# A change to a kernel

A Trainium2 kernel in raw Bass. Each change is traced through the code before it is run; then its result is given, and at the end why.

## The inputs

From the reference program:

~~~python
D_MODEL = 1024
BATCH = 1
SEQ = 128
DEPTH = 2
DEC_BATCH = 1
DEC_SEQ = 2048
PAST_LEN = 256
GRID_W = 64
N_MIXERS = 2
N_ATTN_LAYERS = (DEPTH + 1) // 2
N_MLSTM_LAYERS = DEPTH // 2
HEAD_DIM = 64
N_HEADS = D_MODEL // HEAD_DIM
N_KV_HEADS = N_HEADS // 4
GROUP = N_HEADS // N_KV_HEADS
WINDOW = 128
QBLK = 128
KWIN = QBLK + 2 * WINDOW
ROPE_BASE = 10000.0
ATTN_Q_DIM = N_HEADS * HEAD_DIM
ATTN_KV_DIM = N_KV_HEADS * HEAD_DIM
ATTN_IN_DIM = 2 * ATTN_Q_DIM + 2 * ATTN_KV_DIM
M_HEADS = 8
M_HD = D_MODEL // M_HEADS
M_DIM = M_HEADS * M_HD
M_CHUNK = 64
M_IN_DIM = 5 * M_DIM + 4 * M_HEADS
EPS = 1e-6
kernel_name = 'hybrid_dit_swa_mlstm_step'
_drawn_inputs = setup_inputs
def setup_inputs(seed: int = 0) -> dict:
    key = jax.random.key(seed)
    ks = jax.random.split(key, 24)
    def nrm(k, shape, s):
        return s * jax.random.normal(k, shape, dtype=jnp.float32)
    D = D_MODEL
    i_bias = nrm(ks[19], (N_MLSTM_LAYERS, 2, M_HEADS), 0.1)
    f_bias = 3.0 + nrm(ks[20], (N_MLSTM_LAYERS, 2, M_HEADS), 0.5)
    b_gates = jnp.stack([i_bias[:, 0], f_bias[:, 0], i_bias[:, 1], f_bias[:, 1]], axis=1).reshape(N_MLSTM_LAYERS, 4 * M_HEADS)
    return {
        'x_prompt': nrm(ks[0], (BATCH, SEQ, D), 1.0),
        'x_sample': nrm(ks[1], (DEC_BATCH, DEC_SEQ, D), 1.0),
        'cache_k': nrm(ks[2], (DEC_BATCH, N_ATTN_LAYERS, PAST_LEN, N_KV_HEADS, HEAD_DIM), 1.0),
        'cache_v': nrm(ks[3], (DEC_BATCH, N_ATTN_LAYERS, PAST_LEN, N_KV_HEADS, HEAD_DIM), 1.0),
        'state_C': nrm(ks[4], (DEC_BATCH, N_MLSTM_LAYERS, 2, M_HEADS, M_HD, M_HD), 0.5),
        'state_n': nrm(ks[5], (DEC_BATCH, N_MLSTM_LAYERS, 2, M_HEADS, M_HD), 0.5),
        'state_m': nrm(ks[6], (DEC_BATCH, N_MLSTM_LAYERS, 2, M_HEADS), 0.5),
        'c': nrm(ks[7], (DEC_BATCH, D), 1.0),
        'c_ctx': nrm(ks[8], (D,), 1.0),
        'attn_norm_w': 1.0 + nrm(ks[9], (N_ATTN_LAYERS, D), 0.02),
        'attn_ada_w': nrm(ks[10], (N_ATTN_LAYERS, D, 3 * D), 0.5 * D ** -0.5),
        'attn_ada_b': nrm(ks[11], (N_ATTN_LAYERS, 3 * D), 0.02),
        'attn_w_in': nrm(ks[12], (N_ATTN_LAYERS, D, ATTN_IN_DIM), D ** -0.5),
        'attn_sink': nrm(ks[13], (N_ATTN_LAYERS, N_HEADS), 0.5),
        'attn_w_out': nrm(ks[14], (N_ATTN_LAYERS, ATTN_Q_DIM, D), ATTN_Q_DIM ** -0.5),
        'mlstm_norm_w': 1.0 + nrm(ks[15], (N_MLSTM_LAYERS, D), 0.02),
        'mlstm_ada_w': nrm(ks[16], (N_MLSTM_LAYERS, D, 3 * D), 0.5 * D ** -0.5),
        'mlstm_ada_b': nrm(ks[17], (N_MLSTM_LAYERS, 3 * D), 0.02),
        'mlstm_w_in': nrm(ks[18], (N_MLSTM_LAYERS, D, M_IN_DIM), D ** -0.5),
        'mlstm_b_gates': b_gates,
        'mlstm_w_out': nrm(ks[21], (N_MLSTM_LAYERS, M_DIM, D), M_DIM ** -0.5),
        'final_norm_w': 1.0 + nrm(ks[22], (D,), 0.02),
    }
def setup_inputs(seed=0):
    import zlib
    import numpy as np
    out = dict(_drawn_inputs(seed))
    spreads = {}
    factors = {'state_m': 11.548,
     'attn_norm_w': 2.898,
     'attn_sink': 64.0,
     'final_norm_w': 21.443,
     'cache_k': 8.0,
     'cache_v': 8.0,
     'state_C': 3.294,
     'state_n': 3.922}
    for name, (base, spread) in spreads.items():
        noise = np.random.default_rng([zlib.crc32(name.encode()), seed]).standard_normal(out[name].shape)
        drawn = base * np.exp(spread * noise) if base else spread * noise
        out[name] = __import__('jax').numpy.asarray(drawn.astype(out[name].dtype))
    for name, factor in factors.items():
        out[name] = (out[name] * factor).astype(out[name].dtype)
    return out
~~~

## The kernel

This version passes the check below. Parts that the changes do not touch are left out, as marked.

~~~python
from contextlib import ExitStack
import concourse.bass as bass
from concourse import mybir
F32 = mybir.dt.float32
F32R = mybir.dt.float32r
BF16 = mybir.dt.bfloat16
ALU = mybir.AluOpType
ACT = mybir.ActivationFunctionType
AX = mybir.AxisListType
ds = bass.ds
P = 128
D = 1024
KT = D // P
SAMPLE = 2048
NS = SAMPLE // P
CTX = NS
NT = NS + 1
T = NT * P
PAST = 256
HD = 64
# ... lines 21 to 27 left out
NG = len(GROUPS)
KPAD = PAST
KLAT = KPAD + P
KREQ = KLAT + SAMPLE + P
KCOLS = KREQ + P
VT_LAT = KLAT // P
VT_REQ = KREQ // P
VTILES = KCOLS // P
# ... lines 36 to 51 left out
def at(n):
    return n + 1
def settle(E, eng):
    eng.sem_inc(E.s_tick, 1)
class NormTranspose:
    def __init__(self, E, ctx, layer, src, src_ready):
        nc = E.nc
        self.E, self.layer, self.src, self.src_ready = E, layer, src, src_ready
        sb = lambda n, s, d=F32: ctx.enter_context(nc.sbuf_tensor(f"{n}{layer}", s, d))
        sem = lambda n: E.semaphore(f"{n}{layer}")
# ... lines 62 to 75 left out
        self.bank = [E.bank[4:6], E.bank[6:8]]
# ... lines 77 to 82 left out
    def act_stats(self, eng, n, j):
        self.src_ready(eng, n, j)
        eng.wait_ge(self.s_tp, free(n))
        eng.activation(self.xn[j][:, :], self.src[j][:, :], ACT.Square,
                       accum_out=self.ss[:, j:j + 1]).then_inc(self.s_sq, 1)
        eng.wait_ge(self.s_sq, over(n))
        eng.wait_ge(self.s_rs, free(n))
        eng.activation(self.std[:, j:j + 1], self.ss[:, j:j + 1], ACT.Sqrt,
                       bias=self.E.eps[:, 0:1], scale=1.0 / D).then_inc(self.s_std, 1)
# ... lines 92 to 100 left out
    def pe_transpose(self, eng, n, j):
# ... lines 102 to 104 left out
        for k in range(KT):
            out = self.bank[j][k // 4][:, (k % 4) * P:(k % 4 + 1) * P]
            last = eng.transpose(out, self.xn[j][:, k * P:(k + 1) * P], self.E.ident[:, :])
        last.then_inc(self.s_tp, 1)
    def act_modulate(self, eng, n, j, cond):
        E, l = self.E, self.layer
        eng.wait_ge(self.s_tp, over(n))
        eng.wait_ge(self.s_lo, free(n))
        for k in range(4):
            last = eng.activation(self.htmp[j][:, k, :], self.bank[j][0][:, k * P:(k + 1) * P],
                                  ACT.Identity, bias=E.hshift[:, l, cond, k:k + 1],
                                  scale=E.hscale[:, l, cond, k:k + 1])
        last.then_inc(self.s_ha, 1)
    def dve_modulate(self, eng, n, j, cond):
        E, l = self.E, self.layer
        eng.wait_ge(self.s_tp, over(n))
        for k in range(4, KT):
            last = eng.tensor_scalar(self.htmp[j][:, k, :], self.bank[j][1][:, (k - 4) * P:(k - 3) * P],
# ... lines 123 to 134 left out
def phase_pre(E):
    nc = E.nc
    with ExitStack() as ctx:
        sb = lambda n, s, d=F32: ctx.enter_context(nc.sbuf_tensor(n, s, d))
        sem = lambda n: E.semaphore(n)
# ... lines 140 to 166 left out
        with nc.Block() as block:
# ... lines 168 to 305 left out
            def _(pe):
                pe.sem_inc(N.s_tp, 2)
                pe.wait_ge(s_const, 96)
                pe.transpose(vecps[:, 0:48], vecrows[:, :], E.ident[0:48, 0:48]).then_inc(s_vec, 1)
                pe.wait_ge(s_ck, 64)
                for t in range(2):
                    for h in range(NKV):
                        ins = pe.transpose(E.bank[4 + t][:, h * P:(h + 1) * P],
                                           ckr[:, t, h, :, :].rearrange("p r d -> p (r d)"), E.ident[:, :])
                    ins.then_inc(s_ckt, 1)
                pe.wait_ge(s_silu, 7)
                def turn(n):
                    layer, c = n // 6, n % 6
                    pe.wait_ge(s_row, n + 1)
                    if layer == 1:
                        pe.wait_ge(s_mod, 1)
                    for b in range(4):
                        at0 = ((c % 2) * 4 + b) * 33
                        ins = pe.transpose(modps[c // 2][:, at0:at0 + 33], mod_rows[c % 2][:, b * P:(b + 1) * P],
                                           E.ident[0:33, 0:33])
                    ins.then_inc(s_turned, 1)
                for n in range(12):
# ... lines 328 to 335 left out
                    if 1 <= c <= 4:
                        turn(n - 1)
                pe.wait_ge(s_ckc, 1)
                pair_loop(pe, lambda n, j, i, last: N.pe_transpose(pe, n, j))
class Projection:
    def __init__(self, E, ctx, tag, blocks_per_iter):
        nc = E.nc
        self.E, self.B = E, blocks_per_iter
        sb = lambda n, s, d=F32: ctx.enter_context(nc.sbuf_tensor(f"{tag}_{n}", s, d))
        sem = lambda n: E.semaphore(f"{tag}_{n}")
# ... lines 346 to 353 left out
    def sp_load(self, sp, n, pieces):
        sp.wait_ge(self.s_lo, at(n * 2))
        settle(self.E, sp)
        for c0, src in pieces:
            w = src.shape[-1]
            sp.dma_start(self.raw[:, :, c0:c0 + w], src).then_inc(self.s_raw, 16)
    def pool_hi(self, pool, n, loads):
        pool.wait_ge(self.s_raw, at(loads * 16))
        for half in range(2):
# ... lines 363 to 366 left out
            settle(self.E, pool)
            k = slice(4 * half, 4 * half + 4)
            pool.tensor_copy(self.hi[:, k, :], self.raw[:, k, :]).then_inc(self.s_hi, 1)
    def act_hi(self, act, n, loads):
        act.wait_ge(self.s_raw, at(loads * 16))
        for half in range(2):
# ... lines 373 to 376 left out
            k = slice(4 * half, 4 * half + 4)
            act.copy(self.hi[:, k, :], self.raw[:, k, :]).then_inc(self.s_hi, 1)
    def dve_lo(self, dve, n):
        for half in range(2):
            dve.wait_ge(self.s_hi, at(n * 2 + half + 1))
            k = slice(4 * half, 4 * half + 4)
            dve.tensor_tensor(self.lo[:, k, :], self.raw[:, k, :], self.hi[:, k, :],
                              ALU.subtract).then_inc(self.s_lo, 1)
    def pe_unit(self, pe, n, g, bank):
        E = self.E
        t0, t1 = GROUPS[g]
        tok = slice(t0 * P, t1 * P)
# ... lines 389 to 398 left out
def phase_attn(E):
    nc = E.nc
    SWAP = [(p + 16) % 32 for p in range(32)]
    with ExitStack() as ctx:
# ... lines 403 to 416 stand in the diff
        negm = sb("negm", [P, 2, 2])
        rsum = sb("rsum", [P, 2, 2])
# ... lines 419 to 425 stand in the diff
        (s_shuf, s_cos, s_rope, s_gth, s_release, s_kdup, s_vT, s_vS, s_kvo, s_kvst, s_ckl, s_cvl,
         s_const, s_pad, s_sin) = (sem(x) for x in (
# ... lines 428 to 438 stand in the diff
        ROPES = 3 * NG
        def kv_columns(kv):
            return [(0, w_in[:, :, ds(kv * HD + 2 * D, HD)]), (HD, w_in[:, :, ds(kv * HD + (2 * D + NKV * HD), HD)])]
# ... lines 442 to 447 stand in the diff
            return t0 * P, lat * P, (t1 - t0) * P - lat * P
        E.start_at_one()
        with nc.Block() as block:
            @block.sync
            def _(sp):
                sp.dma_start(sink[:, :], E.a["attn_sink"].partition_broadcast(P)).then_inc(s_const, 16)
                J.sp_load(sp, 0, kv_columns(0))
                def head(kv, last):
                    rope = 0
                    def load_weights(m):
                        col = (0 if kinds[m] == "q" else D) + (m - 1) // 2 * P
                        J.sp_load(sp, kv * 5 + m, [(0, w_in[:, :, ds(kv * (2 * P) + col, P)])])
                    for m, kind in enumerate(kinds):
                        if m < 4:
                            load_weights(m + 1)
                        if kind == "kv":
                            sp.wait_ge(s_S, at(kv * (2 * NU)))
                            settle(E, sp)
                            with nc.allow_non_contiguous_dma(reason="rows of one head"):
# ... lines 467 to 474 stand in the diff
                                b = rope % 2
                                if rope >= 2:
                                    sp.wait_ge(s_rope, at(kv * ROPES + rope - 1))
                                else:
# ... lines 479 to 481 left out
                        if kind == "kv":
                            sp.wait_ge(s_kvo, at(kv * 2 + 2))
                            settle(E, sp)
                            with nc.allow_non_contiguous_dma(reason="rows of one head"):
                                sp.dma_start(E.new_k[:, ds(kv * HD, HD)], kvout[:, 0, :]).then_inc(s_kvst, 16)
                                sp.dma_start(E.new_v[:, ds(kv * HD, HD)], kvout[:, 1, :]).then_inc(s_kvst, 16)
                        if kind == "g":
                            sub = m // 2 - 1
                            if sub == 1 and not last:
                                J.sp_load(sp, kv * 5 + 5, kv_columns(kv + 1))
                            sp.wait_ge(s_og, at(kv * (2 * NT) + (sub + 1) * NT))
                            sp.dma_start(E.ogT_dram[ds(kv * 2 + sub, 1), :, :].rearrange("a p t -> (a p) t"), gT[:, :]).then_inc(s_ogst, 16)
                all_heads(sp, NKV, head)
                sp.wait_ge(s_ogst, at(16 * 2 * NKV))
                sp.wait_ge(s_kvst, at(32 * NKV))
            @block.gpsimd
# ... lines 498 to 505 stand in the diff
                    for m, kind in enumerate(kinds):
# ... lines 507 to 520 stand in the diff
                        rows, dst, off = (HD, kT, KLAT) if kind == "kv" else (P, qT, 0)
                        for g in range(NG):
                            t0, wl, wc = lat_ctx(g)
                            b = rope % 2
                            if g == NG - 1:
# ... lines 526 to 528 left out
                            prod = pool.tensor_tensor(shuf[b][0:rows, 0:wl], shuf[b][0:rows, 0:wl],
                                                      cs[b][0:rows, 1, 0:wl], ALU.mult)
                            prod.then_inc(s_sin, 1)
                            pool.wait_ge(s_sin, at(kv * ROPES + rope + 1))
                            o = dst[0:rows, off + t0:off + t0 + wl]
                            pool.tensor_tensor(o, o, shuf[b][0:rows, 0:wl], ALU.add).then_inc(s_rope, 1)
# ... lines 535 to 537 left out
            def _(act):
                act.wait_ge(s_const, at(16))
                act.mul(nsink[:, :], sink[:, :], -1.0).then_inc(s_const, 1)
                with act.Fori(0, NKV) as kv:
                    for g in range(NG):
# ... lines 543 to 546 left out
                        ins = act.copy(kT[HD:P, KLAT + t0:KLAT + t0 + wl], kT[0:HD, KLAT + t0:KLAT + t0 + wl])
                        if wc:
                            act.copy(kT[HD:P, KREQ:KREQ + P], kT[0:HD, KREQ:KREQ + P]).then_inc(s_kdup, 1)
                        else:
                            ins.then_inc(s_kdup, 1)
                    act.wait_ge(s_pv, at(kv * (2 * NT)))
                    for r, (a, z) in enumerate(VGROUPS):
# ... lines 554 to 564 stand in the diff
                    act.copy(kvout[:, 0, :], E.bank[7][:, 0:HD]).then_inc(s_kvo, 1)
                    act.copy(kvout[:, 1, :], E.bank[6][:, 0:HD]).then_inc(s_kvo, 1)
                    for sub in range(2):
                        for g in range(NG):
                            t0, t1 = GROUPS[g]
# ... lines 570 to 572 left out
                            act.wait_ge(J.s_unit, at(kv * (5 * NG) + u + 1))
                            act.wait_ge(s_release, at(kv * (5 * NG) + u - 1))
                            act.activation(gth[e][:, 0:w], E.bank[u % 4][:, 0:w], ACT.Tanh, scale=0.5).then_inc(s_gth, 1)
                        base = kv * (2 * NU) + sub * NU
                        bbase = kv * (2 * NT) + sub * NT
# ... lines 578 to 607 stand in the diff
                def rope_unit(kv, rope, u, rows, dst, off, req, g):
                    t0, wl, wc = lat_ctx(g)
                    b = rope % 2
                    bank = E.bank[u % 4]
                    dve.wait_ge(J.s_unit, at(kv * (5 * NG) + u + 1))
                    dve.wait_ge(s_rope, at(kv * ROPES + (rope - 1 if rope >= 2 else 0)))
                    settle(E, dve)
                    dve.stream_shuffle(shuf[b][0:rows, 0:wl], bank[0:rows, 0:wl], SWAP).then_inc(s_shuf, 1)
                    dve.wait_ge(s_cs[b], at(kv * (16 * (8 - b)) + 16 * (rope // 2 + 1)))
                    ins = dve.tensor_tensor(dst[0:rows, off + t0:off + t0 + wl], bank[0:rows, 0:wl],
                                            cs[b][0:rows, 0, 0:wl], ALU.mult)
                    ins.then_inc(s_cos, 1)
                    if wc:
                        ins = dve.tensor_copy(dst[0:rows, req:req + P], bank[0:rows, wl:wl + P])
                    return ins
                J.dve_lo(dve, 0)
                def head(kv, last):
                    rope = 0
                    for m, kind in enumerate(kinds):
                        for g in range(NG):
# ... lines 628 to 630 left out
                            tok = slice(t0 * P, t1 * P)
                            if g == NG - 1 and m < 4:
                                J.dve_lo(dve, kv * 5 + m + 1)
                            if kind == "kv":
                                if g == 0:
                                    dve.wait_ge(s_ogst, at(kv * 32))
                                    dve.wait_ge(s_S, at(kv * (2 * NU)))
                                rope_unit(kv, rope, u, HD, kT, KLAT, KREQ, g)
                                dve.tensor_copy(gT[HD:P, tok], E.bank[u % 4][HD:P, 0:w]).then_inc(s_release, 1)
                                rope += 1
                            elif kind == "q":
                                if g == 0 and m == 3:
                                    dve.wait_ge(s_S, at(kv * (2 * NU) + NU))
                                ins = rope_unit(kv, rope, u, P, qT, 0, CTX * P, g)
                                if lat_ctx(g)[2]:
                                    ins.then_inc(s_release, 1)
                                else:
                                    dve.wait_ge(s_cos, at(kv * ROPES + rope + 1))
                                    dve.sem_inc(s_release, 1)
                                rope += 1
                            else:
# ... lines 652 to 654 left out
                                if g == 0 and m == 4:
                                    dve.wait_ge(s_ogst, at(kv * 32 + 16))
                                dve.wait_ge(s_gth, at(kv * (2 * NG) + (m // 2 - 1) * NG + g + 1))
                                dve.scalar_tensor_tensor(gT[:, tok], gth[e][:, 0:w], 1.0, E.bank[u % 4][:, 0:w],
                                                         ALU.add, ALU.mult).then_inc(s_release, 1)
# ... lines 660 to 662 left out
                        base = kv * (2 * NU) + sub * NU
                        bbase = kv * (2 * NT) + sub * NT
                        def softmax_max(w):
                            b, hh = w // 2, w % 2
                            head = kv * 4 + (2 * sub + hh)
                            dve.wait_ge(s_S, at(base + w + 1))
                            dve.tensor_reduce(mx[:, w % 2:w % 2 + 1], scores_of(w), AX.X, ALU.max).then_inc(s_mx, 1)
                            dve.wait_ge(s_mx, at(base + w + 1))
                            dve.wait_ge(s_p, at(base + (2 * b - 2 if b >= 2 else 0)))
                            dve.wait_ge(s_sarg, at(bbase + (b - 1 if b >= 2 else 0)))
                            dve.tensor_scalar(negm[:, b % 2, hh:hh + 1], mx[:, w % 2:w % 2 + 1], -(HD ** -0.5),
                                              nsink[:, ds(head, 1)], ALU.mult, ALU.min).then_inc(s_nm, 1)
                            if hh == 1:
                                dve.wait_ge(s_nm, at(base + w + 1))
# ... lines 677 to 715 stand in the diff
            def _(pe):
                pe.wait_ge(s_pad, at(4))
                with pe.Fori(0, NKV) as kv:
                    for m, kind in enumerate(kinds):
                        for g in range(NG):
# ... lines 721 to 723 left out
                            if u < 4 and m == 0:
                                pe.wait_ge(s_p, at(kv * (2 * NU)))
                            if m == 3:
                                pe.wait_ge(s_p, at(kv * (2 * NU) + NU))
                            J.pe_unit(pe, kv * 5 + m, g, E.bank[u % 4])
# ... lines 729 to 736 stand in the diff
                                    ins = pe.transpose(E.bank[4 + r][:, (t - a) * HD:(t - a + 1) * HD],
                                                       gT[HD:P, t * P:(t + 1) * P], E.ident[HD:P, HD:P])
                                ins.then_inc(s_vT, 1)
                            pe.wait_ge(s_kdup, at(kv * NG + NG))
                            pe.transpose(E.bank[7][:, 0:P], kT[:, KREQ:KREQ + P], E.ident[:, :]).then_inc(s_vT, 1)
# ... lines 742 to 744 left out
                        base = kv * (2 * NU) + sub * NU
                        bbase = kv * (2 * NT) + sub * NT
                        pe.wait_ge(s_rope, at(kv * ROPES + NG * (2 + sub)))
                        pe.wait_ge(s_release, at(kv * (5 * NG) + NG * (m + 1)))
                        if sub == 0:
                            pe.wait_ge(s_kdup, at(kv * NG + NG))
# ... lines 751 to 800 stand in the diff
    with ExitStack() as ctx:
        sb = lambda n, s, d=F32: ctx.enter_context(nc.sbuf_tensor(f"{n}_out{layer}", s, d))
        sem = lambda n: E.semaphore(f"{n}_out{layer}")
        w = sb("w", [P, KT, D])
        og = [sb(f"og{j}", [P, KT, P]) for j in range(2)]
# ... lines 806 to 811 left out
        s_og = [sem(f"og_loaded{j}") for j in range(2)]
# ... lines 813 to 830 left out
        def split_hi(act, n, j, i):
            act.wait_ge(s_og[j], i * 16 + 16)
            act.wait_ge(s_y, free(n))
            act.copy(og_hi[j][:, :, :], og[j][:, :, :]).then_inc(s_oghi, 1)
# ... lines 835 to 839 left out
        with nc.Block() as block:
            @block.sync
            def _(sp):
# ... lines 843 to 845 left out
                for s in s_st:
                    sp.sem_inc(s, 1)
                def tile(n, j, i, last):
                    sp.wait_ge(s_oglo if last_layer else s_y, free(n))
                    settle(E, sp)
                    with nc.allow_non_contiguous_dma(reason="512-byte rows"):
                        sp.dma_start(og[j][:, :, :], E.ogT_dram[:, :, ds(n * P, P)].rearrange("k p t -> p k t")).then_inc(s_og[j], 16)
                    sp.wait_ge(x_read, free(n))
                    settle(E, sp)
                    sp.wait_ge(s_st[j], i * 16 + 1)
                    settle(E, sp)
                    if last_layer:
                        src = E.x1_dram[ds(n * P, P), :]
                    else:
                        src = E.a["x_prompt"][0] if last else E.x_tile(n)
                    sp.dma_start(xb[j][:, :], src).then_inc(s_x[j], 16)
                    if last:
# ... lines 863 to 868 left out
            def _(pool):
                pool.sem_inc(s_x1, 2)
                if not last_layer:
                    pool.sem_inc(N.s_hi, 2)
                def tile(n, j, i, last):
# ... lines 874 to 880 left out
            def _(act):
                for half in range(2):
                    k = slice(4 * half, 4 * half + 4)
                    act.dma_start(w[:, k, :], w_out.rearrange("(k p) m -> p k m", p=P)[:, k, :]).then_inc(s_w[half], 16)
                if last_layer:
                    for s in (s_sq, s_std, s_oghi):
                        act.sem_inc(s, 2)
                    for k in range(KT):
                        if k % 4 == 0:
                            act.wait_ge(s_w[k // 4], 16)
                        act.copy(w_hi[:, k, :], w[:, k, :]).then_inc(s_whi, 1)
# ... lines 892 to 895 left out
                def tile(n, j, i, last):
# ... lines 897 to 899 left out
                    if not last_layer:
                        act.dma_start(E.x1_dram[ds(n * P, P), :], xb[j][:, :]).then_inc(s_st[j], 16)
# ... lines 902 to 906 left out
                    act.activation(y[j][:, :], xb[j][:, :], ACT.Square, accum_out=ss[:, j:j + 1]).then_inc(s_sq, 1)
                    act.wait_ge(s_sq, over(n))
                    act.wait_ge(s_rs, free(n))
                    act.activation(std[:, j:j + 1], ss[:, j:j + 1], ACT.Sqrt, bias=E.eps[:, 0:1],
                                   scale=1.0 / D).then_inc(s_std, 1)
# ... lines 912 to 987 left out
ROWS = 64
# ... lines 989 to 991 left out
def phase_gates(E):
    nc = E.nc
    with ExitStack() as ctx:
        sb = lambda n, s, d=F32: ctx.enter_context(nc.sbuf_tensor(f"gt_{n}", s, d))
        sem = lambda n: E.semaphore(f"gt_{n}")
        raw, w_hi, w_lo = sb("w", [P, KT, P]), sb("w_hi", [P, KT, P], F32R), sb("w_lo", [P, KT, P], F32R)
        bias = sb("bias", [P, 1])
# ... lines 999 to 1006 left out
        with nc.Block() as block:
            @block.sync
            def _(sp):
                sp.dma_start(E.causal[:, :, :], E.a["causal_mask"]).then_inc(s_m0, 16)
                sp.wait_ge(s_zero, 4)
                with nc.allow_non_contiguous_dma(reason="gate columns and short vectors"):
# ... lines 1013 to 1023 left out
                    rows = E.rows_dram.rearrange("h c q t -> q h c t")
# ... lines 1025 to 1069 left out
            def _(act):
                act.wait_ge(s_w, 128)
                for g, (t0, t1) in enumerate(GROUPS):
# ... lines 1073 to 1075 left out
                    act.activation(nat4[:, 0:(t1 - t0) * P], E.bank[g][:, 0:(t1 - t0) * P], ACT.Identity,
                                   bias=bias[:, 0:1]).then_inc(s_nat, 1)
# ... lines 1078 to 1092 left out
            def _(dve):
# ... lines 1094 to 1145 left out
                for q in range(3):
                    dve.wait_ge(s_tr, q + 1)
                    for x in range(3):
                        n = min(8, NT - 8 * x)
                        src = E.bank[(3 * q + x) % 8][:, 0:n * ROWS].rearrange("p (c d y) -> p c d y", d=2, y=32)
                        ins = dve.tensor_copy(E.cols[:, 8 * x:8 * x + n, q, :, :], src[:, :, :, 0:MH])
                    ins.then_inc(s_col, 1)
def phase_mlstm(E):
# ... lines 1154 to 1156 left out
    with ExitStack() as ctx:
        sb = lambda n, s, d=F32: ctx.enter_context(nc.sbuf_tensor(f"m_{n}", s, d))
        sem = lambda n: E.semaphore(f"m_{n}")
        kT, qT, gT = sb("kT", [P, T]), sb("qT", [P, T]), sb("gT", [P, T])
# ... lines 1161 to 1168 left out
        den = [sb(f"den{j}", [P, 2]) for j in range(2)]
# ... lines 1170 to 1179 left out
        (s_E, s_qw, s_W, s_S, s_P, s_num, s_den, s_rec, s_part, s_hm, s_hT, s_og, s_ogst) = (sem(x) for x in (
            "exponent", "q_weighted", "weights", "scores", "products", "num_done", "den", "recip", "part",
            "h_ready", "h_turned", "gated", "stored"))
# ... lines 1183 to 1185 left out
        NU = 5 * NG
# ... lines 1187 to 1192 left out
        with nc.Block() as block:
# ... lines 1194 to 1245 left out
            def _(act):
                with act.Fori(0, MH) as h:
                    def evac(u):
# ... lines 1249 to 1251 left out
                        src = E.bank[u % 4][:, 0:w]
# ... lines 1253 to 1294 left out
                    for s in range(NT + 1):
# ... lines 1296 to 1300 left out
                        if c >= 0:
                            act.wait_ge(s_rec, at(h * NT + c + 1))
                            act.wait_ge(s_hm, at(h * NT + max(c - 1, 0)))
                            act.activation(part[c % 2][:, :], num_bank(c)[:, 0:MHD], ACT.Copy,
                                           scale=rec[c % 2][:, 0:1]).then_inc(s_part, 1)
# ... lines 1306 to 1456 left out
def build(nc, a, outs):
    E = Env()
    E.nc, E.a = nc, a
    (E.out_prompt, E.out_sample, new_k, new_v, E.new_C, E.new_n, E.new_m) = outs
    E.out_prompt = E.out_prompt[0]
    E.out_sample = E.out_sample[0]
    E.new_k = new_k[0, 0].rearrange("s h d -> s (h d)")
    E.new_v = new_v[0, 0].rearrange("s h d -> s (h d)")
    E.cache_v = a["cache_v"][0, 0].rearrange("(t p) h d -> p t (h d)", p=P)
    E.x_tile = lambda n: a["x_sample"][0, ds(n * P, P), :] if not isinstance(n, int) else a["x_sample"][0, n * P:(n + 1) * P, :]
    dram = lambda n, s: nc.dram_tensor(n, s, F32, kind="Internal").ap()
    E.gates_dram = dram("gate_rows", [2, 2, D])
    E.ckt_dram = dram("cached_keys_turned", [P, NKV * PAST])
    E.ogT_dram = dram("gated_output", [KT, P, T])
    E.x1_dram = dram("layer0_output", [T, D])
    E.rows_dram = dram("gate_rows_mlstm", [MH, NT, 4, P])
    E.decay_dram = dram("decays", [2, MH, NT])
    with ExitStack() as ctx:
        sb = lambda n, s, d=F32: ctx.enter_context(nc.sbuf_tensor(n, s, d))
        E.s_tick = ctx.enter_context(nc.semaphore("tick"))
# ... lines 1477 to 1480 left out
        E.semaphore = semaphore
# ... lines 1482 to 1485 left out
        E.start_at_one = start_at_one
# ... lines 1487 to 1491 left out
        E.PS = ctx.enter_context(nc.psum_tensor("psum", [P, 8, 512], F32))
        E.bank = [E.PS[:, b, :] for b in range(8)]
        E.ident = sb("ident", [P, P])
        E.eps = sb("eps", [P, 1])
        E.one = sb("one", [P, 1])
        E.hscale = sb("hscale", [P, 2, 2, KT])
        E.hshift = sb("hshift", [P, 2, 2, KT])
        with ExitStack() as c1:
            E.h_hi = c1.enter_context(nc.sbuf_tensor("h_hi", [P, KT, T], F32R))
            E.h_lo = c1.enter_context(nc.sbuf_tensor("h_lo", [P, KT, T], F32R))
            with ExitStack() as c2:
                E.wmask = c2.enter_context(nc.sbuf_tensor("wmask", [P, 3, 3 * P], BF16))
                E.identb = c2.enter_context(nc.sbuf_tensor("identb", [P, P], BF16))
# ... lines 1505 to 1553 left out
~~~

## The check

Each version is built for the chip and then run in the instruction-level simulator with its race detector on. The run must end, and the outputs must be finite and agree with the reference within bounds. A version can fail by a data race, a semaphore race, a deadlock, NaN or inf, wrong values, a read of memory that it has not written, or a refusal by the build. The simulator fills memory that was never written with NaN and refuses most reads of bytes that still belong to an earlier tile. The race detector takes semaphore waits and drains, with what follows from them, as order. Queue order serves between TensorE's matmuls and transposes, except in the row-tile case below; on another engine it does not order a compute instruction's write after an earlier compute instruction's read, whatever the distance. It also counts as data races, when nothing orders them, two engines on one PSUM bank and 32-partition quadrant, reads included; two matmuls from different row tiles of one tiling mode into one bank and quadrant; and two Pool instructions in which different Q7 cores both read or both write the same 16 partitions, the cores being counted from each operand's start partition. A wait on an engine's compute instruction covers its earlier compute instructions. Most reads of SBUF or PSUM bytes last written under another tensor's name are refused, padding included.

## Change 1, to the kernel above

~~~diff
--- before.py
+++ after.py
@@ -403,14 +403,14 @@
         sb = lambda n, s, d=F32: ctx.enter_context(nc.sbuf_tensor(n, s, d))
         sem = lambda n: E.semaphore(n)
         kT = sb("kT", [P, KCOLS])
-        vS = sb("vS", [P, VTILES, 2, HD])
+        vS = sb("vS", [P, VTILES, HD])
         qT = sb("qT", [P, T])
         gT = sb("gT", [P, T])
         cs = [sb(f"cs{b}", [P, 2, 512]) for b in range(2)]
         shuf = [sb(f"shuf{b}", [P, 512]) for b in range(2)]
         prob = [sb(f"prob{b}", [P, 640]) for b in range(4)]
         gth = prob[0:2]
-        probT = [sb(f"probT{b}", [P, 5, 2, P]) for b in range(2)]
+        probT = [sb(f"probT{b}", [P, 2, 5, P]) for b in range(2)]
         sink = sb("sink", [P, NHEAD])
         nsink = sb("nsink", [P, NHEAD])
         mx = sb("mx", [P, 2])
@@ -419,7 +419,7 @@
         sarg = sb("sarg", [P, 2, 2])
         esink = sb("esink", [P, 2, 2])
         den = sb("den", [P, 2, 2])
-        rden = sb("rden", [P, 2, 2])
+        rden = sb("rden", [P, 2, 2, HD])
         kvout = sb("kvout", [P, 2, HD])
         J = Projection(E, ctx, "attn", 5)
         s_cs = [sem(f"rotary_loaded{b}") for b in range(2)]
@@ -428,11 +428,10 @@
             "shuffled", "times_cos", "rotated", "gate_tanh", "proj_bank_free", "k_doubled",
             "v_turned", "v_stored", "kv_out_ready", "kv_out_stored", "cached_k_loaded", "cached_v_loaded",
             "sink_loaded", "pads_zero", "times_sin"))
-        s_pTc2 = sem("probsT_last_ready")
-        (s_S, s_mx, s_nm, s_p, s_pn, s_pT, s_pTc, s_pv, s_sarg, s_es, s_den, s_rd, s_og, s_ogst) = (
-            sem(x) for x in ("scores", "row_max", "neg_max", "probs", "probs_normalised", "probs_turned",
-                             "probsT_ready", "pv_done", "sink_minus_max", "sink_exp", "denominator", "recip_den",
-                             "o_gated", "o_stored"))
+        (s_S, s_mx, s_nm, s_p, s_pT, s_pTA, s_pTB, s_pv, s_sarg, s_es, s_den, s_rd, s_R, s_gr, s_og, s_ogst) = (
+            sem(x) for x in ("scores", "row_max", "neg_max", "probs", "probs_turned", "probsT_first_ready",
+                             "probsT_second_ready", "pv_done", "sink_minus_max", "sink_exp", "denominator", "recip_den",
+                             "recip_spread", "gate_over_den", "o_gated", "o_stored"))
         w_in = E.a["attn_w_in"][0].rearrange("(k p) m -> p k m", p=P)
         NU = 2 * NT
         kinds = ["kv", "q", "g", "q", "g"]
@@ -442,6 +441,7 @@
         def scores_of(w):
             pair = E.PS[:, 2 * (w % 2):2 * (w % 2) + 2, :].rearrange("p a n -> p (a n)")
             return pair[:, 256:896] if w // 2 < CTX else pair[:, 512:512 + P]
+        weighted, spread = E.bank[6][:, 0:P], E.bank[6][:, P:2 * P]
         def lat_ctx(g):
             t0, t1 = GROUPS[g]
             lat = min(t1, NS) - t0
@@ -467,8 +467,7 @@
                                 sp.dma_start(kT[:, 0:PAST], E.ckt_dram[:, ds(kv * PAST, PAST)]).then_inc(s_ckl, 16)
                                 sp.wait_ge(s_pv, at(kv * (2 * NT)))
                                 settle(E, sp)
-                                for copy in range(2):
-                                    sp.dma_start(vS[:, 0:2, copy, :], E.cache_v[:, :, ds(kv * HD, HD)]).then_inc(s_cvl, 16)
+                                sp.dma_start(vS[:, 0:2, :], E.cache_v[:, :, ds(kv * HD, HD)]).then_inc(s_cvl, 16)
                         if kind != "g":
                             for g in range(NG):
                                 t0, wl, wc = lat_ctx(g)
@@ -498,8 +497,8 @@
             def _(pool):
                 pool.memset(kT[:, KPAD:KPAD + P], 0.0).then_inc(s_pad, 1)
                 pool.memset(kT[:, KREQ - P:KREQ], 0.0).then_inc(s_pad, 1)
-                pool.memset(vS[:, KPAD // P, :, :], 0.0).then_inc(s_pad, 1)
-                pool.memset(vS[:, KREQ // P - 1, :, :], 0.0).then_inc(s_pad, 1)
+                pool.memset(vS[:, KPAD // P, :], 0.0).then_inc(s_pad, 1)
+                pool.memset(vS[:, KREQ // P - 1, :], 0.0).then_inc(s_pad, 1)
                 J.pool_hi(pool, 0, 2)
                 def head(kv, last):
                     rope = 0
@@ -507,14 +506,6 @@
                         if kind == "g":
                             if m < 4:
                                 J.pool_hi(pool, kv * 5 + m + 1, kv * 6 + m + 3)
-                            base = kv * (2 * NU) + (m // 2 - 1) * NU
-                            bbase = kv * (2 * NT) + (m // 2 - 1) * NT
-                            for w in range(NU):
-                                b, hh = w // 2, w % 2
-                                pool.wait_ge(s_rd, at(bbase + b + 1))
-                                settle(E, pool)
-                                x = prob[w % 4][:, 0:(640 if b < CTX else P)]
-                                pool.tensor_scalar(x, x, rden[:, b % 2, hh:hh + 1], None, ALU.mult).then_inc(s_pn, 1)
                             if m == 4 and not last:
                                 J.pool_hi(pool, kv * 5 + 5, kv * 6 + 8)
                             continue
@@ -554,11 +545,10 @@
                         act.wait_ge(s_vT, at(kv * 4 + r + 1))
                         n_lat = min(z, NS) - a
                         src = E.bank[4 + r][:, 0:(z - a) * HD].rearrange("p (t d) -> p t d", d=HD)
-                        twice = lambda x, n: x.unsqueeze(2).to_broadcast([P, n, 2, HD])
                         if n_lat:
-                            ins = act.copy(vS[:, VT_LAT + a:VT_LAT + a + n_lat, :, :], twice(src[:, 0:n_lat, :], n_lat))
+                            ins = act.copy(vS[:, VT_LAT + a:VT_LAT + a + n_lat, :], src[:, 0:n_lat, :])
                         if z > NS:
-                            ins = act.copy(vS[:, VT_REQ:VT_REQ + 1, :, :], twice(src[:, CTX - a:CTX - a + 1, :], 1))
+                            ins = act.copy(vS[:, VT_REQ:VT_REQ + 1, :], src[:, CTX - a:CTX - a + 1, :])
                         ins.then_inc(s_vS, 1)
                     act.wait_ge(s_kvst, at(kv * 32))
                     act.wait_ge(s_vT, at(kv * 4 + 4))
@@ -578,30 +568,30 @@
                         def sink_exp(b):
                             act.wait_ge(s_sarg, at(bbase + b + 1))
                             act.activation(esink[:, b % 2, :], sarg[:, b % 2, :], ACT.Exp).then_inc(s_es, 1)
-                        def pT_copy(w):
-                            b, hh = w // 2, w % 2
-                            act.wait_ge(s_pT, at(base + w + 1))
+                        def turned_second(b):
+                            act.wait_ge(s_pT, at(base + 2 * b + 2))
+                            act.wait_ge(s_pv, at(bbase + (b - 1 if b >= 2 else 0)))
+                            n = 4 if b < CTX else 1
+                            ins = act.copy(probT[b % 2][:, 1, 0:n, :],
+                                           E.bank[5][:, 0:n * P].rearrange("p (t q) -> p t q", t=n))
                             if b < CTX:
-                                act.wait_ge(s_pv, at(bbase + (b - 1 if b >= 2 else 0)))
-                                act.copy(probT[b % 2][:, 3:5, hh, :],
-                                         E.bank[5][:, 0:2 * P].rearrange("p (t q) -> p t q", t=2)).then_inc(s_pTc2, 1)
-                            else:
-                                act.sem_inc(s_pTc2, 1)
-                        for s in range(NU + 3):
-                            if s < NU:
-                                w = s
-                                b, hh = w // 2, w % 2
-                                act.wait_ge(s_nm, at(base + w + 1))
-                                act.wait_ge(s_pT, at(base + (w - 3 if w >= 4 else 0)))
-                                act.wait_ge(s_den, at(bbase + (b - 1 if b >= 2 else 0)))
-                                n = 640 if b < CTX else P
-                                act.activation(prob[w % 4][:, 0:n], scores_of(w), ACT.Exp,
-                                               bias=negm[:, b % 2, hh:hh + 1], scale=HD ** -0.5,
-                                               accum_out=rsum[:, b % 2, hh:hh + 1]).then_inc(s_p, 1)
-                                if hh == 1:
-                                    sink_exp(b)
-                            if s >= 3:
-                                pT_copy(s - 3)
+                                ins = act.copy(probT[b % 2][:, :, 4, :],
+                                               E.bank[7][:, 0:2 * P].rearrange("p (h q) -> p h q", h=2))
+                            ins.then_inc(s_pTB, 1)
+                        for s in range(NT + 1):
+                            if s < NT:
+                                b, n = s, 640 if s < CTX else P
+                                for hh in range(2):
+                                    w = 2 * b + hh
+                                    act.wait_ge(s_nm, at(base + w + 1))
+                                    act.wait_ge(s_pT, at(base + (w - 3 if w >= 4 else 0)))
+                                    act.wait_ge(s_den, at(bbase + (b - 1 if b >= 2 else 0)))
+                                    act.activation(prob[w % 4][:, 0:n], scores_of(w), ACT.Exp,
+                                                   bias=negm[:, b % 2, hh:hh + 1], scale=HD ** -0.5,
+                                                   accum_out=rsum[:, b % 2, hh:hh + 1]).then_inc(s_p, 1)
+                                sink_exp(b)
+                            if s >= 1:
+                                turned_second(s - 1)
             @block.vector
             def _(dve):
                 dve.wait_ge(s_const, at(17))
@@ -677,39 +667,38 @@
                                 dve.wait_ge(s_es, at(bbase + (b - 1 if b >= 2 else 0)))
                                 dve.tensor_tensor(sarg[:, b % 2, :], negm[:, b % 2, :],
                                                   sink[:, ds(kv * 4 + 2 * sub, 2)], ALU.add).then_inc(s_sarg, 1)
-                        def pT_copy(w):
-                            b, hh = w // 2, w % 2
-                            dve.wait_ge(s_pT, at(base + w + 1))
+                        def turned_first(b):
+                            dve.wait_ge(s_pT, at(base + 2 * b + 1))
                             dve.wait_ge(s_pv, at(bbase + (b - 1 if b >= 2 else 0)))
-                            n = 3 if b < CTX else 1
-                            dve.tensor_copy(probT[b % 2][:, 0:n, hh, :],
-                                            E.bank[4][:, 0:n * P].rearrange("p (t q) -> p t q", t=n)).then_inc(s_pTc, 1)
+                            n = 4 if b < CTX else 1
+                            dve.tensor_copy(probT[b % 2][:, 0, 0:n, :],
+                                            E.bank[4][:, 0:n * P].rearrange("p (t q) -> p t q", t=n)).then_inc(s_pTA, 1)
                         def denominators(b):
                             p = b % 2
                             dve.wait_ge(s_p, at(base + 2 * b + 2))
                             dve.wait_ge(s_es, at(bbase + b + 1))
                             dve.tensor_tensor(den[:, p, :], rsum[:, p, :], esink[:, p, :], ALU.add).then_inc(s_den, 1)
                             dve.wait_ge(s_den, at(bbase + b + 1))
-                            dve.wait_ge(s_pn, at(base + (2 * b - 2 if b >= 2 else 0)))
-                            dve.reciprocal(rden[:, p, :], den[:, p, :]).then_inc(s_rd, 1)
+                            dve.wait_ge(s_R, at(bbase + (b - 1 if b >= 2 else 0)))
+                            dve.reciprocal(rden[:, p, :, :], den[:, p, :].unsqueeze(2).to_broadcast([P, 2, HD])).then_inc(s_rd, 1)
                         def gate(b):
+                            g = gT[:, b * P:(b + 1) * P]
+                            dve.wait_ge(s_R, at(bbase + b + 1))
+                            dve.scalar_tensor_tensor(g, spread, 0.5, g, ALU.mult, ALU.mult).then_inc(s_gr, 1)
                             dve.wait_ge(s_pv, at(bbase + b + 1))
-                            for hh in range(2):
-                                g = gT[HD * hh:HD * hh + HD, b * P:(b + 1) * P]
-                                ins = dve.scalar_tensor_tensor(
-                                    g, E.bank[6 + b % 2][HD * hh:HD * hh + HD, hh * P:(hh + 1) * P], 0.5, g,
-                                    ALU.mult, ALU.mult)
-                            ins.then_inc(s_og, 1)
-                        for s in range(NU + 5):
-                            if s < NU:
-                                softmax_max(s)
-                            if s >= 2 and s % 2 == 0 and (s - 2) // 2 < NT:
-                                denominators((s - 2) // 2)
-                            if 3 <= s < NU + 3:
-                                pT_copy(s - 3)
-                            if s >= 6 and s % 2 == 0:
-                                gate((s - 6) // 2)
-                            if s == NU + 3 and m == 4 and not last:
+                            dve.wait_ge(s_gr, at(bbase + b + 1))
+                            dve.tensor_tensor(g, weighted, g, ALU.mult).then_inc(s_og, 1)
+                        for s in range(NT + 2):
+                            if 1 <= s < NT + 1:
+                                denominators(s - 1)
+                            if s < NT:
+                                softmax_max(2 * s)
+                                softmax_max(2 * s + 1)
+                            if 1 <= s < NT + 1:
+                                turned_first(s - 1)
+                            if s >= 2:
+                                gate(s - 2)
+                            if s == NT and m == 4 and not last:
                                 J.dve_lo(dve, kv * 5 + 5)
                 all_heads(dve, NKV, head)
             @block.tensor
@@ -729,8 +718,8 @@
                         if kind == "kv":
                             pe.wait_ge(s_release, at(kv * (5 * NG) + NG))
                             pe.wait_ge(s_og, at(kv * (2 * NT)))
-                            pe.wait_ge(s_pTc, at(kv * (2 * NU)))
-                            pe.wait_ge(s_pTc2, at(kv * (2 * NU)))
+                            pe.wait_ge(s_pTA, at(kv * (2 * NT)))
+                            pe.wait_ge(s_pTB, at(kv * (2 * NT)))
                             settle(E, pe)
                             for r, (a, z) in enumerate(VGROUPS):
                                 for t in range(a, z):
@@ -751,50 +740,56 @@
                             pe.wait_ge(s_vS, at(kv * 3 + 3))
                             pe.wait_ge(s_kvo, at(kv * 2 + 2))
                             pe.wait_ge(s_ckl, at(kv * 16 + 16))
-                            pe.wait_ge(s_cvl, at(kv * 32 + 32))
-                        def scores(w):
-                            b, hh = w // 2, w % 2
-                            if w >= 2:
-                                pe.wait_ge(s_p, at(base + w - 1))
-                            r = slice(HD * hh, HD * hh + HD)
-                            q = qT[r, b * P:(b + 1) * P]
-                            s0, s1 = E.bank[2 * (w % 2)], E.bank[2 * (w % 2) + 1]
+                            pe.wait_ge(s_cvl, at(kv * 16 + 16))
+                        def scores(b):
+                            if b >= 1:
+                                pe.wait_ge(s_p, at(base + 2 * b))
+                            rows = [slice(HD * hh, HD * hh + HD) for hh in range(2)]
+                            q = [qT[r, b * P:(b + 1) * P] for r in rows]
                             if b == CTX:
-                                pe.matmul(s1[:, 0:P], q, kT[r, KREQ:KREQ + P], start=True, stop=True).then_inc(s_S, 1)
+                                for hh, r in enumerate(rows):
+                                    pe.matmul(E.bank[2 * hh + 1][:, 0:P], q[hh], kT[r, KREQ:KREQ + P],
+                                              start=True, stop=True).then_inc(s_S, 1)
                                 return
                             mask = 0 if b == 0 else 2 if b == NS - 1 else 1
                             k0 = KLAT + (b - 1) * P
-                            pe.matmul(s0[:, 256:512], q, kT[r, 0:PAST], start=True, stop=True)
-                            pe.matmul(s1[:, 0:3 * P], q, kT[r, k0:k0 + 3 * P], start=True, stop=False)
-                            pe.matmul(s1[:, 0:3 * P], E.identb[:, :], E.wmask[:, mask, :], start=False,
-                                      stop=True).then_inc(s_S, 1)
-                        def turn(w):
-                            b = w // 2
-                            pe.wait_ge(s_pn, at(base + w + 1))
-                            if w >= 1:
-                                pe.wait_ge(s_pTc, at(base + w))
-                                pe.wait_ge(s_pTc2, at(base + w))
-                            for t in range(5 if b < CTX else 1):
-                                out = E.bank[4 + t // 3][:, (t % 3) * P:(t % 3 + 1) * P]
-                                ins = pe.transpose(out, prob[w % 4][:, t * P:(t + 1) * P], E.ident[:, :])
-                            ins.then_inc(s_pT, 1)
+                            for hh, r in enumerate(rows):
+                                pe.matmul(E.bank[2 * hh][:, 256:512], q[hh], kT[r, 0:PAST], start=True, stop=True)
+                            for hh, r in enumerate(rows):
+                                pe.matmul(E.bank[2 * hh + 1][:, 0:3 * P], q[hh], kT[r, k0:k0 + 3 * P], start=True, stop=False)
+                            for hh in range(2):
+                                pe.matmul(E.bank[2 * hh + 1][:, 0:3 * P], E.identb[:, :], E.wmask[:, mask, :], start=False,
+                                          stop=True).then_inc(s_S, 1)
+                        def turn(b):
+                            pe.wait_ge(s_pTA, at(bbase + b))
+                            pe.wait_ge(s_pTB, at(bbase + b))
+                            for hh in range(2):
+                                w = 2 * b + hh
+                                pe.wait_ge(s_p, at(base + w + 1))
+                                for t in range(5 if b < CTX else 1):
+                                    out = E.bank[4 + hh][:, t * P:(t + 1) * P] if t < 4 else E.bank[7][:, hh * P:(hh + 1) * P]
+                                    ins = pe.transpose(out, prob[w % 4][:, t * P:(t + 1) * P], E.ident[:, :])
+                                ins.then_inc(s_pT, 1)
                         def pv(b):
-                            pe.wait_ge(s_pTc, at(base + 2 * b + 2))
-                            pe.wait_ge(s_pTc2, at(base + 2 * b + 2))
-                            pe.wait_ge(s_og, at(bbase + (b - 1 if b >= 2 else 0)))
+                            pe.wait_ge(s_pTA, at(bbase + b + 1))
+                            pe.wait_ge(s_pTB, at(bbase + b + 1))
+                            pe.wait_ge(s_rd, at(bbase + b + 1))
+                            pe.wait_ge(s_og, at(bbase + b))
+                            pe.transpose(spread, rden[:, b % 2, :, :].rearrange("p h d -> p (h d)"),
+                                         E.ident[:, :]).then_inc(s_R, 1)
                             tiles = [0, 1] + [VT_LAT + b + x for x in (-1, 0, 1)] if b < CTX else [VT_REQ]
                             for t, v in enumerate(tiles):
-                                ins = pe.matmul(E.bank[6 + b % 2][:, 0:2 * P], vS[:, v, :, :].rearrange("p a d -> p (a d)"),
-                                                probT[b % 2][:, t, :, :].rearrange("p h q -> p (h q)"),
-                                                start=(t == 0), stop=(t == len(tiles) - 1))
+                                for hh in range(2):
+                                    ins = pe.matmul(weighted[HD * hh:HD * hh + HD, :], vS[:, v, :], probT[b % 2][:, hh, t, :],
+                                                    start=(t == 0), stop=(t == len(tiles) - 1))
                             ins.then_inc(s_pv, 1)
-                        for s in range(NU + 4):
-                            if s < NU:
+                        for s in range(NT + 2):
+                            if s < NT:
                                 scores(s)
-                            if s >= 5 and s % 2 == 1:
-                                pv((s - 5) // 2)
-                            if 3 <= s < NU + 3:
-                                turn(s - 3)
+                            if 1 <= s < NT + 1:
+                                turn(s - 1)
+                            if s >= 2:
+                                pv(s - 2)
 def phase_out(E, layer):
     nc = E.nc
     last_layer = layer == 1
~~~

### Trace

1. The hunks, in order.
- Allocations: `vS` loses its doubling axis, `probT` becomes [P, 2, 5, P], `rden` becomes [P, 2, 2, HD].
- Semaphores: `s_pn`, `s_pTc`, `s_pTc2` go; `s_pTA`, `s_pTB`, `s_R`, `s_gr` come.
- New views: `weighted` = bank 6 columns 0:128, `spread` = bank 6 columns 128:256.
- SP: one cached-V DMA per head, `s_cvl` +16.
- Pool: memsets reshaped; the normalising loop and its `s_rd` wait removed.
- ACT: single copies into `vS`; `turned_second(b)` reads banks 5 and 7; the loop runs per block.
- DVE: `turned_first(b)` reads bank 4; reciprocal is broadcast; `gate(b)` reads `spread`, then `weighted`.
- PE: new waits before the V transposes, `s_cvl` count, `scores`, `turn` and `pv` per block; `pv` writes bank 6 only.

2. Counts. NT = 17, NU = 34. `s_pTA`, `s_pTB`, `s_R`, `s_gr`, `s_pv` and `s_og` each rise once per block, 17 per sub, 34 per kv, which matches `bbase = kv * (2 * NT) + sub * NT`. `s_pT`, `s_S` and `s_p` rise twice per block, 34 per sub, matching `base`. `s_cvl` gets one DMA per kv, and the wait is `at(kv * 16 + 16)`. The body of `E.start_at_one` is left out. The counts agree.

3. Bank 6 between PE and DVE. In `pv(b)`:
`pe.transpose(spread, ...).then_inc(s_R, 1)`
is followed with no wait by the matmuls
`pe.matmul(weighted[HD * hh:HD * hh + HD, :], vS[:, v, :], probT[...])`, whose last carries `s_pv`.
In `gate(b)`:
`dve.wait_ge(s_R, at(bbase + b + 1))`
`dve.scalar_tensor_tensor(g, spread, 0.5, g, ...).then_inc(s_gr, 1)`
`dve.wait_ge(s_pv, at(bbase + b + 1))`
Take kv = 0, sub = 0, b = 0. The transpose raises `s_R` from 1 to 2, and DVE waits for `at(1)` = 2. PE then issues ten matmuls (tiles 0, 1, VT_LAT−1, VT_LAT, VT_LAT+1, two heads each) into bank 6, partitions 0:64 and 64:128, which is all four quadrants. DVE reads bank 6 columns 128:256 on all 128 partitions.

4. Does anything put the DVE read after those matmuls? The waits DVE passes before it in step s = 2 are those of `denominators(1)` (`s_p`, `s_es`, `s_den`, `s_R` at `at(0)`), `softmax_max(4)` and `(5)` (`s_S` up to `at(6)`, raised by `scores(2)`), `turned_first(1)` (`s_pT` at `at(3)`, raised within `turn(1)`; `s_pv` at `at(0)` = 1, the start value), and `s_R` = 2. On PE, step s = 2 runs `scores(2)`, `turn(1)`, `pv(0)`, so all these increments come from instructions ahead of the `pv(0)` matmuls. The wait on `s_pv` at `at(1)` stands one line after the read. The read is not ordered after the matmuls.

5. Does anything put the matmuls after the DVE read? PE's waits in `pv(0)` are `s_pTA`, `s_pTB`, `s_rd` at `at(1)` and `s_og` at `at(0)`, all ahead of the transpose on which the read itself depends. PE never waits on `s_gr`. The Trainium skill, page "PSUM — Partial Sum Buffer", states that two engines on one bank and quadrant collide even at disjoint columns, so the separate column ranges do not help. The check counts this pairing as a data race. It is present at b = 0, and again at b = 8 (DVE's earlier `s_pv` wait in `turned_first(9)` is `at(8)`, only `pv(7)`) and at b = 16 (two matmuls on VT_REQ).

6. Can the program reach that point, or does it hang first? PE s = 0: `scores(0)`, `s_S` to 3. DVE s = 0: both maxima, `s_nm`, `s_sarg`. ACT s = 0: two Exp, `s_p` to 3, `sink_exp(0)`. PE s = 1: `scores(1)` needs `s_p` ≥ `at(2)` = 3, met; `turn(0)` needs `at(0)` on both copy semaphores, met. DVE s = 1: `denominators(0)`, maxima 2 and 3, `turned_first(0)`. ACT s = 1: Exp 2 and 3, `turned_second(0)`. PE s = 2: `scores(2)` needs `s_p` ≥ `at(4)`, `turn(1)` needs both copies of block 0, `pv(0)` needs `s_rd` ≥ `at(1)`. All are supplied. Later, `pv(1)` waits on `s_og` from `gate(0)` at DVE s = 2, whose needs all lie in PE s ≤ 2. `denominators(2)` waits on `s_R` ≥ `at(1)`, from `pv(0)`. No cycle forms.

7. Scores across row tiles. Head 0 uses rows 0:64, head 1 rows 64:128. Head 0 writes banks 0 and 1, head 1 banks 2 and 3, so the two row tiles never share a bank. `scores(b)` waits on `s_p` ≥ `at(base + 2b)`, the Exp of w = 2b−1; that Exp waited on `s_nm`, after DVE's reduce, and covers the earlier Exp. Banks 0 to 3 are free by then.

8. Banks 4, 5, 7. DVE reads bank 4 after `s_pT` ≥ `at(2b+1)`, while PE writes the head-1 transposes into banks 5 and 7 only. ACT reads banks 5 and 7 after `at(2b+2)`, the last transpose. `turn(b+1)` waits for both copies. At b = 0 the waits `at(bbase)` cover the previous sub, and `s_vS` and `s_kvo` cover ACT's V and `kvout` reads. At b = 16, n = 1 and bank 7 is neither written nor read. These banks are guarded.

9. Accumulation in bank 6. The two heads open groups with `start=True` in partitions 0:64 and 64:128, different quadrants, which that same page treats as independent. `spread` is written before and only its bits are cleared, not its data. Values: the transpose of `rden` [q, (h d)] gives [(h d), q], matching `gT`'s layout, so g·0.5·(1/den)·weighted equals the old product.

10. SBUF reuse. `rden[:, p]` is rewritten by `denominators(b)` after `s_R` ≥ `at(b−1)`, the transpose of block b−2. `probT[b % 2]` is rewritten after `s_pv` ≥ `at(b−1)`. `prob[w % 4]` is rewritten after `s_pT` ≥ `at(w−3)`. `rsum` is guarded by `s_den`. The second DVE op on `g` waits on `s_gr`. The next `pv` waits on `s_og` ≥ `at(b)` before touching bank 6. Each has its line.

11. The removed Pool loop. `J.pool_hi` for the next weights now runs earlier. It waits on `s_raw`; its other waits (lines 363 to 366) are left out.

12. Legality and space. Both `gate` ops take one PSUM input and one SBUF input. The matmul output starts at partitions 0 and 64 with M = 64. `vS` shrinks, and `rden` grows by about 1 KiB per partition. The Trainium skill does not say anything against a broadcast input to `reciprocal`.

13. Weighing. No refusal, hang or miscount shows in the printed lines. The unordered pair of steps 3 to 5, DVE reading `spread` and PE writing `weighted` in bank 6, exists on every schedule from the first block of the first head. The forecast is a PSUM bank conflict reported as a data race.

Verdict before the run: it fails with a data race (chance of passing: 4 in 100).

### Result

The version failed with a data race.

~~~text
PsumBankConflict: PSUM bank conflict (core 0): DVE READ(psum) and the earlier PE WRITE(psum) both use PSUM bank 6, partitions 0-31, and nothing orders them: the earlier instruction is PE instruction #699 and engine DVE is only synchronized with PE instructions through #690.
Prior Instruction I-5425 :  PE Matmult out=[dt.float32@psum_set+3072:[[4096, 64], [1, 128]]] in=[dt.float32@probT0_set+512:[[1280, 128], [1, 128]], dt.float32@vS_set+256:[[1344, 128], [1, 64]]] start_tensor_calc=False stop_tensor_calc=True tile_size=(128, 64) tile_position=(0, 0) 
Current Instruction I-2474 : DVE TensorScalarPtr wait:S[recip_spread]>=R[DVE_tmp_2414] out=[dt.float32@gT_set:[[2176, 128], [1, 128]]] in=[dt.float32@psum_set+3200:[[4096, 128], [1, 128]], 0.5, dt.float32@gT_set:[[2176, 128], [1, 128]]] op0=AluOpType.mult reverse0=False op1=AluOpType.mult reverse1=False apply_transpose=False is_tensor_scalar_addr=False is_scalar_tensor_tensor=True is_tensor_tensor_scan=False negate_second_output=False  update:S[gate_over_den]++1
~~~

## Trying a fix

Steps 3 to 5 found this: DVE reads `spread` (offset 3200, bank 6) on `recip_spread` alone, synchronized through PE #690, while #699, a `weighted` matmul at 3072, is unordered. The matmuls must wait for that read; `s_gr` already marks it and keeps `spread` read first.

~~~diff
--- before.py
+++ after.py
@@ -778,4 +778,5 @@
                             pe.transpose(spread, rden[:, b % 2, :, :].rearrange("p h d -> p (h d)"),
                                          E.ident[:, :]).then_inc(s_R, 1)
+                            pe.wait_ge(s_gr, at(bbase + b + 1))
                             tiles = [0, 1] + [VT_LAT + b + x for x in (-1, 0, 1)] if b < CTX else [VT_REQ]
                             for t, v in enumerate(tiles):
~~~

The wait puts every `weighted` matmul of block b after the DVE read of `spread`. The count fits: `s_gr` rises once per block, 17 per sub. The new risk is a cycle, but `gate(b)` needs only scores(b + 2), `turn(b + 1)` and the transpose, all ahead of the wait on PE, and DVE waits for `s_pv` of block b only later. A fault hidden behind the first remains possible. Chance of passing: 87 in 100.

The patched version passed the check.

The run confirms that the added `s_gr` wait removes the conflict and brings no deadlock; the patched version was not run on a chip. The patch cures the fault. It gives up overlapping the first `gate` multiply with the same block's matmuls. Waiting on `s_pv` before that multiply would be another place. The forecast's "needs only" is inexact: `turned_first(b + 1)` also waits for `pv(b - 1)`, likewise ahead on PE.

## Why change 1 failed

The rule that decides the case is in the Trainium skill, page "PSUM — Partial Sum Buffer": two engines on one bank and quadrant collide even at disjoint columns. The check applies the same rule. Before the change, `gate` waited on `s_pv` ahead of its PSUM reads.

A chip can be harmed too, since nothing in the failing version keeps the two accesses apart in time: by that page, an overlap raises `PSUM_COLLISION` and the reader mostly gets wrong data.

The trace in hindsight. Steps 3 to 5 decided it, and they hold.

Step 2 counted the new semaphores without the body of `E.start_at_one`, which is left out; step 11 rested on the left-out waits of `pool_hi`; step 12 had no rule for the broadcast input to `reciprocal`. The failing run built and reached bank 6, and the patched version keeps the Pool removal, the broadcast reciprocal and the two accumulation groups of step 9. Its pass settles those doubts for the check, not for the chip.

To carry over. When a change packs two results into different columns of one PSUM bank, check not only that a reader on another engine waits for the write of its own columns, but also that every other TensorE write to that bank and quadrant is ordered before or after the read.
